# A change to a kernel

A Trainium2 kernel in Tile. Each change is traced through the code before it is run; then its result is given, and at the end why.

## The inputs

From the reference program:

~~~python
D_MODEL = 1024
BATCH = 1
SEQ = 1024
DEPTH = 2
CTX_LEN = 256
GRID_W = 64
D_RWKV = D_MODEL // 2
RWKV_HEAD = 64
N_RWKV_HEADS = D_RWKV // RWKV_HEAD
LORA_W = 64
LORA_A = 64
LORA_G = 128
N_DIR = 2
RWKV_COLS = 3 * D_RWKV + N_DIR * LORA_W + N_DIR * LORA_A + LORA_G
N_MLA_HEADS = 8
QK_NOPE = 64
QK_ROPE = 32
QK_DIM = QK_NOPE + QK_ROPE
V_HEAD = 64
Q_LORA = 384
KV_LORA = 256
MLA_COLS = Q_LORA + KV_LORA + QK_ROPE
IN_COLS = RWKV_COLS + MLA_COLS
D_MIX = D_RWKV + N_MLA_HEADS * V_HEAD
D_FF = 2816
CONV_W = 3
Q_BLOCK = 128
ROPE_BASE = 10000.0
DEEPNORM_ALPHA = (2 * DEPTH) ** 0.25
DEEPNORM_BETA = (8 * DEPTH) ** -0.25
LN_EPS = 1e-5
RMS_EPS = 1e-6
GN_EPS = 64e-5
kernel_name = "hymba_rwkv7_mla_convffn_deepnorm_dit"
F32 = jnp.float32
~~~

The reference program's inputs, by name, type and shape:

~~~text
x: float32 [1, 1024, 1024]
c: float32 [1, 1024]
ctx: float32 [1, 256, 1024]
c_ctx: float32 [1024]
w_ada: float32 [2, 1024, 6144]
b_ada: float32 [2, 6144]
w_in: float32 [2, 1024, 2592]
rwkv_conv: float32 [2, 3, 1920]
w0: float32 [2, 2, 512]
w_b: float32 [2, 2, 64, 512]
a0: float32 [2, 2, 512]
a_b: float32 [2, 2, 64, 512]
g_b: float32 [2, 128, 512]
k_k: float32 [2, 512]
k_a: float32 [2, 512]
r_k: float32 [2, 8, 64]
gn_g: float32 [2, 512]
gn_b: float32 [2, 512]
q_norm_g: float32 [2, 384]
w_uq: float32 [2, 384, 768]
kv_norm_g: float32 [2, 256]
w_ukv: float32 [2, 256, 1024]
w_o: float32 [2, 1024, 1024]
ln1_g: float32 [2, 1024]
ln1_b: float32 [2, 1024]
w_up: float32 [2, 1024, 5632]
ffn_conv_w: float32 [2, 3, 5632]
ffn_conv_b: float32 [2, 5632]
w_down: float32 [2, 2816, 1024]
ln2_g: float32 [2, 1024]
ln2_b: float32 [2, 1024]
~~~

## The kernel

This version passes the check below. Parts that the changes do not touch are left out, as marked.

~~~python
import math
from contextlib import ExitStack
import concourse.bass as bass
import concourse.tile as tile
from concourse import mybir
F32 = mybir.dt.float32
F32R = mybir.dt.float32r
AF = mybir.ActivationFunctionType
ALU = mybir.AluOpType
AX = mybir.AxisListType
PSUM = bass.MemoryType.PSUM
DRAM = bass.MemoryType.DRAM
DEPTH = 2
NLAT = 1024
NCTX = 256
NTOK = NLAT + NCTX
D = 1024
KT = 8
H = 8
NP = 4
# ... lines 21 to 23 left out
RMS_EPS = 1e-6
GN_EPS = 64e-5
QK_SCALE = 96 ** -0.5
C0 = math.exp(-0.5)
SEGS = [(0, 512), (512, 512), (1024, 256)]
CUTS = [(0,), (1,), (2,)]
PV_CONV = 0
PV_W0 = 45
PV_A0 = 53
PV_KK = 61
PV_KA = 65
PV_RK = 69
PV_GNG = 73
PV_GNB = 77
PV_QN = 81
PV_KVN = 84
# ... lines 40 to 42 left out
PV_BA = 294
PV_N = 342
# ... lines 45 to 47 left out
CO_LE = 320
CO_REV = 384
CO_I32 = 448
CO_SEL = 480
CO_ONE = 482
# ... lines 53 to 59 stand in the diff
    return ap.to_broadcast(shape)
def segs_of(need_ctx):
    return SEGS if need_ctx else SEGS[:2]
class Kern:
    def __init__(self, tc, a, out, dbg=None):
# ... lines 65 to 68 left out
    def run(self):
        tc, nc, a = self.tc, self.nc, self.a
        with ExitStack() as st:
            dp = st.enter_context(tc.tile_pool(name="dram", bufs=1, space=DRAM))
            cp = st.enter_context(tc.tile_pool(name="const", bufs=1, reuse_waits="tile"))
            self.cst = cp.tile([128, CO_N], F32, name="cst")
            nc.sync.dma_start(out=self.cst, in_=a["consts"])
            self.ident = self.cst[:, CO_ID:CO_ID + 128]
            self.mhalf = cp.tile([128, 16], F32, name="mhalf")
            nc.vector.memset(self.mhalf, -0.5)
            self.mods = [dp.tile([2, 6, D], F32, name=f"mods{l}") for l in range(DEPTH)]
            self.xres = [dp.tile([NTOK, D], F32, name=f"xres{i}") for i in range(3)]
            self.bkD = [dp.tile([2, 2, NP, 128, NTOK], F32, name=f"bkD{l}") for l in range(DEPTH)]
            self.kkD = [dp.tile([2, 2, NP, 128, NTOK], F32, name=f"kkD{l}") for l in range(DEPTH)]
            self.vtD = [dp.tile([2, NTOK // 128, 128, NP, 128], F32, name=f"vtD{l}") for l in range(DEPTH)]
# ... lines 84 to 88 left out
            self.gD = [dp.tile([NP, 128, NTOK], F32, name=f"gD{l}") for l in range(DEPTH)]
            self.boD = [dp.tile([NP, 128, NTOK], F32, name=f"boD{l}") for l in range(DEPTH)]
# ... lines 91 to 98 left out
            with tc.tile_pool(name="uT0", bufs=1, reuse_waits="tile") as up:
# ... lines 100 to 104 left out
            with tc.tile_pool(name="uT1", bufs=1, reuse_waits="tile") as up:
# ... lines 106 to 111 left out
            with tc.tile_pool(name="uT2", bufs=1, reuse_waits="tile") as up:
# ... lines 113 to 118 left out
    def mod_setup(self, st, bufs, pp):
        tc, nc, a = self.tc, self.nc, self.a
        M = self.M = Ctx()
        M.p = st.enter_context(tc.tile_pool(name="mod", bufs=bufs, reuse_waits="tile"))
        M.pp = pp
        cc = M.p.tile([128, 8, 2], F32, name="cc", bufs=1)
        nc.sync.dma_start(out=cc, in_=a["cc"])
        M.sc = M.p.tile([128, 8, 32], F32, name="sc", bufs=1)
        nc.gpsimd.memset(M.sc, 0.0)
        nc.scalar.activation(M.sc[:, :, 0:2], cc, AF.Silu)
    def mod_tile(self):
        return self.M.p.tile([128, 4, 256], F32, name="wt", tag="wt", bufs=5)
# ... lines 131 to 164 stand in the diff
    def fold(self, l, which, lp, n):
        nc = self.nc
        g, b = [bc(self.pv[lp][:, None, PV_LN + 8 * j:PV_LN + 8 * j + 8], [128, 2, 8]) for j in (2 * n, 2 * n + 1)]
        sh, sc = self.msc[l][:, which], self.msc[l][:, which + 1]
        t = self.msc[l][:, 4]
        nc.vector.tensor_tensor(t, sc, b, op=ALU.mult)
        nc.vector.tensor_tensor(sh, sh, t, op=ALU.add)
        nc.vector.tensor_tensor(sc, sc, g, op=ALU.mult)
    def make_u(self, y, t, l, which, p, pp, eng, uf_bufs=2, dve=False, halves=(0, 1)):
# ... lines 174 to 176 left out
        for hf in halves:
# ... lines 178 to 183 left out
            for j in range(4):
                k = 4 * hf + j
                sh, sc = [self.msc[l][:, which + m, r, k:k + 1] for m in range(2)]
# ... lines 187 to 192 left out
    def first_u(self, p, pp, pj):
        nc, a = self.nc, self.a
        def tile(name, n):
            return p.tile([128, NTOK], F32, name=name, tag="t", bufs=9)[:, :n]
        def load(t):
            x = tile("xt", D)
            nc.sync.dma_start(out=x, in_=self.residual(0, t))
            return x
        k4 = lambda t: t[:, :1024].rearrange("p (k n) -> p k n", k=4)
        spare = [lambda tag=f"{nm}{i}": k4(p.tile([128, NTOK], F32R, name="wt", tag=tag).bitcast(F32))
                 for i in range(3) for nm in ("lh", "ll")]
# ... lines 204 to 210 stand in the diff
                    self.make_u(xt[t], t, 0, 0, p, pp, nc.gpsimd, 2, True, (0,))
        for t in range(10):
            self.make_u(xt[t] if t < 4 else load(t), t, 0, 0, p, pp, nc.gpsimd, 2, True, (1,) if t < 4 else (0, 1))
    def split_w(self, src, n, p):
        nc = self.nc
# ... lines 216 to 222 stand in the diff
            lo = p.tile([128, 512], F32R, name="wlo", tag="wlo")
            nc.vector.tensor_tensor(lo[:, :m], raw[:, :m], hi[:, :m], op=ALU.subtract)
            w.append((hi, lo))
        return w
# ... lines 227 to 238 stand in the diff
        w = [pv[:, wcol + j:wcol + j + 1] for j in range(3)]
        nc.scalar.activation(o[:, f:t], ps[:, f:t], AF.Identity, scale=w[1], bias=0.0 if bias is None else bias)
        for b, e in ((0, NLAT), (NLAT, NTOK)):
            b1, e1 = max(f, b + 1), min(t, e)
            if b1 < e1:
                nc.vector.scalar_tensor_tensor(o[:, b1:e1], ps[:, b1 - 1:e1 - 1], w[0], o[:, b1:e1], op0=ALU.mult, op1=ALU.add)
            b1, e1 = max(f, b), min(t, e - 1)
            if b1 < e1:
                nc.vector.scalar_tensor_tensor(o[:, b1:e1], ps[:, b1 + 1:e1 + 1], w[2], o[:, b1:e1], op0=ALU.mult, op1=ALU.add)
    def in_proj(self, l, up):
# ... lines 249 to 279 stand in the diff
                        h = p.tile([128, NTOK], F32R, name="lh", tag=f"lh{i}")
                        lo = p.tile([128, NTOK], F32R, name="ll", tag=f"ll{i}")
                        nc.scalar.activation(h[:, :n], ps[:, :n], AF.Copy, scale=g)
# ... lines 283 to 298 stand in the diff
                    for t in range(n // 128):
                        nc.tensor.matmul(ps[:, t * 128:(t + 1) * 128], bc(rs[:, t:t + 1], [128, 128]), self.ident,
                                         start=True, stop=True)
                    rb = tmp("rb")
                    nc.scalar.activation(rb[:, :n], ps[:, :n], AF.Copy, scale=scale)
                    return rb
                def times(ps, rb, n):
# ... lines 306 to 316 stand in the diff
                nc.gpsimd.tensor_tensor(kr[:, :NLAT], kr[:, :NLAT], kx[:, :NLAT], op=ALU.add)
                nc.sync.dma_start(out=self.krD[l], in_=kr)
# ... lines 319 to 329 stand in the diff
                    n = 0
                    for k in range(2):
                        for c_, w_ in ((ch, 0), (ch, 1), (cl, 0)):
                            nc.tensor.matmul(ps, c_[k][s][:, o:o + 128], w[k][w_], start=n == 0, stop=n == 5)
                            n += 1
# ... lines 335 to 391 stand in the diff
            nc.gpsimd.memset(rst[:, 0::64], 0.0)
            wb = p.tile([128, 512], F32, name="wb", tag="wb")
            nc.sync.dma_start(out=wb, in_=a["w_b"][l])
            ab = p.tile([128, 512], F32, name="ab", tag="ab")
            nc.sync.dma_start(out=ab, in_=a["a_b"][l])
            hb = p.tile([128, 16], F32, name="hb", tag="hb")
            nc.vector.tensor_scalar(hb, pv[:, PV_W0:PV_W0 + 16], 0.5, None, op0=ALU.mult)
# ... lines 399 to 516 stand in the diff
        self.wo = [None] * 8
        for k in range(N_EARLY - 1, -1, -1):
            self.wo[k] = [wp.tile([128, D], F32R, name=f"{nm}{k}") for nm in ("lo", "hi")][::-1]
        with self.tc.tile_pool(name=f"or{l}", bufs=2, side="right", reuse_waits="tile") as p:
            for k in range(N_EARLY):
                self.split_wo(l, k, p, "raw")
    def split_wo(self, l, k, p, tag):
        nc = self.nc
        hi, lo = self.wo[k]
        for o in (0, 512):
            cols = slice(o, o + 512)
            raw = p.tile([128, 512], F32, name="raw", tag=tag)
# ... lines 529 to 531 left out
    def mixer(self, l, wst):
        tc = self.tc
        with ExitStack() as st:
            R = self.R = Ctx()
            R.pp = st.enter_context(tc.tile_pool(name=f"Rp{l}", bufs=2, space=PSUM, reuse_waits="tile"))
            R.pq = st.enter_context(tc.tile_pool(name=f"Rq{l}", bufs=1, space=PSUM, reuse_waits="tile"))
            self.attn_setup(l, st)
            self.rwkv_setup(l, st)
            need_ctx = l < DEPTH - 1
# ... lines 541 to 563 left out
    def rwkv_setup(self, l, st):
        tc, nc = self.tc, self.nc
        R = self.R
        R.p = st.enter_context(tc.tile_pool(name=f"R{l}", bufs=1, reuse_waits="tile"))
        R.sr = ExitStack()
        R.pr = R.sr.enter_context(tc.tile_pool(name=f"Q{l}", bufs=1, side="right", reuse_waits="tile"))
        R.eps = R.p.tile([128, 1], F32, name="eps")
        nc.gpsimd.memset(R.eps, GN_EPS)
        R.st = {}
# ... lines 573 to 582 left out
        nc, R, p, pp, pv = self.nc, self.R, self.R.p, self.R.pp, self.pv[l]
# ... lines 584 to 590 left out
        sq = tile("sq", "kb")
# ... lines 592 to 594 left out
        nc.scalar.activation(sq, var, AF.Ln, bias=R.eps, scale=1.0 / 64)
        nc.scalar.activation(sq, sq, AF.Exp, scale=-0.5)
        nc.gpsimd.tensor_tensor(y, y, bc(pv[:, None, PV_GNG:PV_GNG + 4, None], [128, 2, NP, 64]), op=ALU.mult)
        nc.vector.tensor_tensor(y, y, sq, op=ALU.mult)
# ... lines 599 to 603 left out
    def rwkv_prep(self, l, i):
        nc = self.nc
        R = self.R
        p, pp, cst = R.pr, R.pp, self.cst
        need_ctx = l < DEPTH - 1
        AB = p.tile([128, 16, 64], F32, name="AB", tag="AB", bufs=2)
        half = [slice(0, 64), slice(64, 128)]
# ... lines 611 to 661 left out
    def rwkv_inv(self, l, i, AB):
        nc = self.nc
        R = self.R
        p, pp, cst = R.pr, R.pp, self.cst
# ... lines 666 to 680 left out
            tmp = p.tile([128, 152], F32, name="tmp", tag="tmp")
# ... lines 682 to 694 left out
        pp, cst = R.pp, self.cst
        AB, TD = R.inv
        X = R.X[i % 2]
        ps = R.pq.tile([128, 16, 32], F32, name="p1", tag="q")
# ... lines 699 to 704 left out
        ps = R.pq.tile([128, 16, 32], F32, name="p2", tag="q")
# ... lines 706 to 714 left out
        p, pp = R.p, R.pq
        X = R.X[i % 2]
        half = [slice(0, 64), slice(64, 128)]
# ... lines 718 to 727 left out
        ps = psum()
# ... lines 729 to 733 left out
        ps = psum()
# ... lines 735 to 779 left out
    def attn_setup(self, l, st):
# ... lines 781 to 783 left out
        A.p = st.enter_context(tc.tile_pool(name=f"A{l}", bufs=1, reuse_waits="tile"))
        A.ps = st.enter_context(tc.tile_pool(name=f"As{l}", bufs=1, space=PSUM, reuse_waits="tile"))
        A.pp = st.enter_context(tc.tile_pool(name=f"Ap{l}", bufs=1, space=PSUM, reuse_waits="tile"))
# ... lines 787 to 793 left out
                raw = p.tile([128, NTOK], F32, name="raw", tag="P", bufs=3)[0:96]
                nc.sync.dma_start(out=raw[0:64], in_=self.kD[l][2 * h + e])
                nc.sync.dma_start(out=raw[64:96], in_=self.krD[l])
                k = p.tile([96, 2, NTOK], F32R, name="ka", tag=f"ka{e}")
# ... lines 798 to 802 left out
        raw = p.tile([96, 2, 128], F32, name="qr", tag="qr", bufs=2)
# ... lines 804 to 808 left out
        k0 = key_segs[0][0]
        nk = NTOK - k0
# ... lines 811 to 847 left out
        half = [slice(0, 64), slice(64, 128)]
# ... lines 849 to 888 left out
        stt = p.tile([128, 2, 6], F32, name="bn", tag="bn", bufs=2)
# ... lines 890 to 903 left out
    def out_proj(self, l, up, wst):
        tc, nc, a = self.tc, self.nc, self.a
        need_ctx = l < DEPTH - 1
        self.alloc_u(up)
        with ExitStack() as st:
            p = st.enter_context(tc.tile_pool(name=f"op{l}", bufs=2, reuse_waits="tile"))
            pp = st.enter_context(tc.tile_pool(name=f"opp{l}", bufs=2, space=PSUM, side="right", reuse_waits="tile"))
            wp = wst.enter_context(tc.tile_pool(name=f"ox{l}", bufs=1, side="right", reuse_waits="tile"))
# ... lines 912 to 921 left out
                self.wo[k] = [wp.tile([128, D], F32R, name=f"{nm}{k}") for nm in ("lo", "hi")][::-1]
# ... lines 923 to 944 left out
                    ps = pp.tile([128, 512], F32, name="ps", tag="ps")
# ... lines 946 to 957 left out
    def ffn(self, l, up):
        tc, nc, a = self.tc, self.nc, self.a
        last = l == DEPTH - 1
        nt = 8 if last else 10
        segs = (0, 1) if last else (0, 1, 2)
        n = nt * 128
        pv = self.pv[l]
        ng = FF_T // 2
        with ExitStack() as st:
            ap = st.enter_context(tc.tile_pool(name=f"fa{l}", bufs=1, reuse_waits="tile"))
            acc = [ap.tile([128, D], F32, name=f"acc{t}") for t in range(nt)]
            fp = st.enter_context(tc.tile_pool(name=f"ff{l}", bufs=1, reuse_waits="tile"))
            pd = st.enter_context(tc.tile_pool(name=f"ffd{l}", bufs=2, space=PSUM, side="right", reuse_waits="tile"))
# ... lines 971 to 981 left out
                        raw = p.tile([128, 512], F32, name="raw", tag="raw", bufs=2)
# ... lines 983 to 985 left out
                        lo = p.tile([128, 512], F32R, name="lo", tag="ulo", bufs=3 if last else 2)
# ... lines 987 to 1013 left out
                    raw = fp.tile([128, 512], F32, name="raw", tag="raw")
# ... lines 1015 to 1019 left out
                    lo = fp.tile([128, 512], F32R, name="lo", tag="dlo", bufs=8)
# ... lines 1021 to 1039 left out
            with ExitStack() as s2:
                p = s2.enter_context(tc.tile_pool(name=f"fu{l}", bufs=1, reuse_waits="tile"))
                pj = s2.enter_context(tc.tile_pool(name=f"ffp{l}", bufs=2, space=PSUM, reuse_waits="tile"))
# ... lines 1043 to 1051 left out
            p = st.enter_context(tc.tile_pool(name=f"fl{l}", bufs=2, reuse_waits="tile"))
            pp = st.enter_context(tc.tile_pool(name=f"flp{l}", bufs=2, space=PSUM, side="right", reuse_waits="tile"))
# ... lines 1054 to 1080 left out
    L = DEPTH
# ... lines 1082 to 1089 left out
    x1, x2 = base + np.arange(0, 32, 2), base + np.arange(1, 32, 2)
    cols = np.concatenate([np.arange(base), np.tile(np.concatenate([x1, x2, x2, x1]), 2)])
# ... lines 1092 to 1096 left out
    pv = [
        feat(f["rwkv_conv"], 3).reshape(L, 128, -1),
        feat(f["w0"], 2).transpose(0, 1, 3, 2).reshape(L, 128, -1),
        feat(f["a0"], 2).transpose(0, 1, 3, 2).reshape(L, 128, -1),
        feat(f["k_k"], 1).reshape(L, 128, -1),
        feat(f["k_a"], 1).reshape(L, 128, -1),
# ... lines 1103 to 1146 left out
    col = np.tile(np.arange(64, dtype=np.float32), rows)
# ... lines 1148 to 1150 left out
    r["rope"] = np.stack([np.tile(cos, (8, 1)), np.tile(sin, (8, 1)), np.tile(np.concatenate([-sin, sin]), (4, 1))])
# ... lines 1152 to 1168 left out
~~~

## The check

Each version is built for the chip and then run in the instruction-level simulator with its race detector on. The run must end, and the outputs must be finite and agree with the reference within bounds. A version can fail by a data race, a semaphore race, a deadlock, NaN or inf, wrong values, a read of memory that it has not written, or a refusal by the build. The simulator fills memory that was never written with NaN and refuses most reads of bytes that still belong to an earlier tile. Tile gives a tile its slot at its first write; tiles of one tag take their slots in the order in which the code first writes them, while other ready work may be reordered; a deadlock over slots is found when the kernel is built.

## Change 1, to the kernel above

~~~diff
--- before.py
+++ after.py
@@ -53,7 +53,8 @@
 CO_H0 = 483
 CO_N = 486
 N_EARLY = 7
-NT = 13
+NT = 12
+NS = 5
 class Ctx:
     pass
 def bc(ap, shape):
@@ -131,34 +132,40 @@
     def modulation(self, l, ch, wtile=None, pj=None):
         nc, a, M = self.nc, self.a, self.M
         cols = slice(ch * 256, (ch + 1) * 256)
-        wt = []
-        for k4 in range(2):
-            w = (wtile or self.mod_tile)()
-            nc.sync.dma_start(out=w, in_=a["w_ada"][l, ch, :, 4 * k4:4 * k4 + 4])
-            wt.append(w)
-        ps = M.pp.tile([128, 512], F32, name="ps", tag="sm")
-        for k in range(8):
-            r = 32 * (k % 4)
-            nc.tensor.matmul(ps[r:r + 32, :256], M.sc[:, k, :], wt[k // 4][:, k % 4, :], start=k < 4, stop=k >= 4)
-        ev = M.p.tile([128, 256], F32, name="ev", tag="ev", bufs=2)
-        nc.vector.tensor_copy(ev, ps[:, :256])
-        sel = self.cst[:, CO_SEL:CO_SEL + 2]
-        s = ch // 4
-        pt = pj.tile([128, 1536], F32, name="pt", tag="pj") if pj else M.pp.tile([128, 512], F32, name="pt", tag="sm")
-        if s in (2, 5):
-            mt = M.p.tile([2, 256], F32, name="mt", tag="mt", bufs=2)
-            nc.sync.dma_start(out=mt, in_=a["b_ada"][l:l + 1, cols].to_broadcast([2, 256]))
-            nc.tensor.matmul(pt[0:2, :256], sel, ev, start=True, stop=True)
-            nc.vector.tensor_tensor(mt, pt[0:2, :256], mt, op=ALU.add)
-            nc.sync.dma_start(out=self.mods[l].rearrange("r s d -> r (s d)")[:, cols], in_=mt)
-            return
-        for i in range(2):
-            nc.tensor.matmul(pt[:, 2 * i:2 * i + 2], ev[:, i * 128:(i + 1) * 128], sel, start=True, stop=True)
-        k = 2 * (ch % 4)
-        dst = self.msc[l][:, s - s // 3, :, k:k + 2]
-        b = bc(self.pv[l][:, None, PV_BA + 2 * ch:PV_BA + 2 * ch + 2], [128, 2, 2])
-        nc.vector.scalar_tensor_tensor(dst, pt[:, 0:4].rearrange("p (k r) -> p r k", r=2), float(s in (1, 4)), b,
-                                       op0=ALU.add, op1=ALU.add)
+        wt, evs = [], []
+        def loads():
+            for k4 in range(2):
+                w = (wtile or self.mod_tile)()
+                nc.sync.dma_start(out=w, in_=a["w_ada"][l, ch, :, 4 * k4:4 * k4 + 4])
+                wt.append(w)
+        def sums():
+            ps = M.pp.tile([128, 512], F32, name="ps", tag="sm")
+            for k in range(8):
+                r = 32 * (k % 4)
+                nc.tensor.matmul(ps[r:r + 32, :256], M.sc[:, k, :], wt[k // 4][:, k % 4, :], start=k < 4, stop=k >= 4)
+            ev = M.p.tile([128, 256], F32, name="ev", tag="ev", bufs=2)
+            nc.vector.tensor_copy(ev, ps[:, :256])
+            evs.append(ev)
+        def results():
+            ev = evs[0]
+            sel = self.cst[:, CO_SEL:CO_SEL + 2]
+            s = ch // 4
+            pt = pj.tile([128, 1536], F32, name="pt", tag="pj") if pj else M.pp.tile([128, 512], F32, name="pt", tag="sm")
+            if s in (2, 5):
+                mt = M.p.tile([2, 256], F32, name="mt", tag="mt", bufs=2)
+                nc.sync.dma_start(out=mt, in_=a["b_ada"][l:l + 1, cols].to_broadcast([2, 256]))
+                nc.tensor.matmul(pt[0:2, :256], sel, ev, start=True, stop=True)
+                nc.vector.tensor_tensor(mt, pt[0:2, :256], mt, op=ALU.add)
+                nc.sync.dma_start(out=self.mods[l].rearrange("r s d -> r (s d)")[:, cols], in_=mt)
+                return
+            for i in range(2):
+                nc.tensor.matmul(pt[:, 2 * i:2 * i + 2], ev[:, i * 128:(i + 1) * 128], sel, start=True, stop=True)
+            k = 2 * (ch % 4)
+            dst = self.msc[l][:, s - s // 3, :, k:k + 2]
+            b = bc(self.pv[l][:, None, PV_BA + 2 * ch:PV_BA + 2 * ch + 2], [128, 2, 2])
+            nc.vector.scalar_tensor_tensor(dst, pt[:, 0:4].rearrange("p (k r) -> p r k", r=2), float(s in (1, 4)), b,
+                                           op0=ALU.add, op1=ALU.add)
+        return loads, sums, results
     def alloc_u(self, up):
         self.U = [[up.tile([128, KT, n], F32R, name=f"u{hl}{s}", tag=f"u{hl}{s}") for hl in range(2)] for s, (_, n) in enumerate(SEGS)]
         self.uh, self.ul = [[[self.U[s][hl][:, k] for s in range(3)] for k in range(KT)] for hl in range(2)]
@@ -204,7 +211,8 @@
         spare += 5 * [self.mod_tile] + 5 * [lambda: k4(tile("wt", NTOK))]
         xt = []
         for i, ch in enumerate((0, 4, 1, 5, 2, 6, 3, 7)):
-            self.modulation(0, ch, lambda: spare.pop(0)(), pj)
+            for step in self.modulation(0, ch, lambda: spare.pop(0)(), pj):
+                step()
             if i == 3:
                 xt = [load(t) for t in range(4)]
                 for t in range(4):
@@ -216,7 +224,7 @@
         w = []
         for o in range(0, n, 512):
             m = min(512, n - o)
-            raw = p.tile([128, 512], F32, name="raw", tag="raw")
+            raw = p.tile([128, 512], F32, name="raw", tag="raw", bufs=3)
             nc.sync.dma_start(out=raw[:, :m], in_=src[:, o:o + m])
             hi = p.tile([128, 512], F32R, name="whi", tag="whi")
             nc.scalar.activation(hi[:, :m], raw[:, :m], AF.Copy)
@@ -227,12 +235,19 @@
     def project(self, ps, w, uh, ul, segs):
         nc = self.nc
         nk = len(uh)
+        gaps = sum(-(-nk // 4) if SEGS[s][1] > 256 else 1 for s in segs)
         for s in segs:
             o, n = SEGS[s]
             for k in range(nk):
                 wh, wl = [x[:, (k % 4) * 128:(k % 4 + 1) * 128] for x in w[k // 4]]
                 for j, (ww, u) in enumerate(((wh, uh), (wh, ul), (wl, uh))):
                     nc.tensor.matmul(ps[:, o:o + n], ww, u[k][s], start=k == 0 and j == 0, stop=k == nk - 1 and j == 2)
+                if k == nk - 1 or (k % 4 == 3 and n > 256):
+                    self.between(-(-len(self.queue) // gaps))
+                    gaps -= 1
+    def between(self, n):
+        for _ in range(min(n, len(self.queue))):
+            self.queue.pop(0)()
     def conv(self, o, ps, wcol, pv, nctx, bias=None, part=None):
         nc = self.nc
         f, t = part or (0, NTOK if nctx else NLAT)
@@ -249,31 +264,59 @@
         tc, nc, a = self.tc, self.nc, self.a
         need_ctx = l < DEPTH - 1
         pv = self.pv[l]
+        segs = (0, 1, 2) if need_ctx else (0, 1)
+        nr = NTOK if need_ctx else NLAT
+        ALL = (0, 1, 2)
+        queue = self.queue = []
         with ExitStack() as st:
-            wp = st.enter_context(tc.tile_pool(name=f"iw{l}", bufs=3, side="right", reuse_waits="tile"))
+            wp = st.enter_context(tc.tile_pool(name=f"iw{l}", bufs=4, side="right", reuse_waits="tile"))
             pj = st.enter_context(tc.tile_pool(name=f"ipj{l}", bufs=2, space=PSUM, reuse_waits="tile"))
             sm = st.enter_context(tc.tile_pool(name=f"ism{l}", bufs=2, space=PSUM, reuse_waits="tile"))
-            todo = []
             if l == 0:
                 self.alloc_u(up)
-                self.mod_setup(st, 2, sm)
-                todo = [(0, ch) for ch in range(8, 24)] + [(1, ch) for ch in range(24)]
-            def col(j, segs):
-                w = self.split_w(a["w_in"][l, j], D, wp)
+            lp = st.enter_context(tc.tile_pool(name=f"il{l}", bufs=1, reuse_waits="tile"))
+            lw, la = [lp.tile([128, NTOK], F32, name=nm) for nm in ("lw", "la")]
+            ws = [a["w_in"][l, j] for j in (18, 19, 20)] + [a["w_uk"][l, j] for j in range(NP)] + [a["w_uv"][l]]
+            ws += [a["w_in"][l, j] for j in (15, 16, 17, 12, 13)] + [a["w_uq"][l, j] for j in range(6)]
+            for q in range(NP):
+                ws += [a["w_in"][l, j] for j in ([4 + q, q, 14, 8 + q] if q == NP - 1 else [4 + q, q, 8 + q])]
+            ws.append(a["g_b"][l])
+            ahead = []
+            def weights():
+                for _ in range(2 - len(ahead)):
+                    if ws:
+                        w = ws.pop(0)
+                        ahead.append(self.split_w(w, w.shape[-1], wp))
+                return ahead.pop(0)
+            def col(segs):
+                w = weights()
                 ps = pj.tile([128, 1536], F32, name="pj", tag="pj")
                 self.project(ps, w, self.uh, self.ul, segs)
                 return ps
-            with tc.tile_pool(name=f"iq{l}", bufs=1, reuse_waits="tile") as p:
+            with ExitStack() as s2:
+                if l == 0:
+                    self.mod_setup(s2, 2, sm)
+                p = s2.enter_context(tc.tile_pool(name=f"iq{l}", bufs=1, reuse_waits="tile"))
                 def tmp(name, dt=F32, rows=128):
                     return p.tile([rows, NTOK], dt, name=name, tag="t", bufs=9)
                 if l == 0:
                     self.first_u(p, sm, pj)
-                def latent(js, gcol, segs, n):
-                    nt, m = n // 128, len(js)
+                todo = [(0, ch) for ch in range(8, 24)] + [(1, ch) for ch in range(24)] if l == 0 else []
+                mods = [self.modulation(*m) for m in todo]
+                steps = [m[0] for m in mods[:2]]
+                for i, m in enumerate(mods):
+                    steps += [m[1]] + [x[0] for x in mods[i + 2:i + 3]] + [m[2]]
+                share = -(-len(steps) // 17)
+                def some():
+                    queue.extend(steps[:share])
+                    del steps[:share]
+                def latent(nj, gcol, segs, n):
+                    nt = n // 128
                     hs, ls = [], []
-                    ssp = sm.tile([128, 512], F32, name="ssp", tag="sm")
-                    for i, j in enumerate(js):
-                        ps = col(j, segs)
+                    ss = p.tile([128, 16], F32, name="ss", tag="ss", bufs=2)
+                    for i in range(nj):
+                        some()
+                        ps = col(segs)
                         g = pv[:, gcol + i:gcol + i + 1]
                         sq = tmp("sq")
                         nc.scalar.activation(sq[:, :n], ps[:, :n], AF.Square)
@@ -283,16 +326,21 @@
                         nc.vector.scalar_tensor_tensor(lo[:, :n], ps[:, :n], g, h[:, :n], op0=ALU.mult, op1=ALU.subtract)
                         hs.append([h[:, o:o + k] for o, k in SEGS])
                         ls.append([lo[:, o:o + k] for o, k in SEGS])
-                        for t in range(nt):
-                            nc.tensor.matmul(ssp[:, i * nt + t:i * nt + t + 1], sq[:, t * 128:(t + 1) * 128],
-                                             self.cst[:, CO_ONE:CO_ONE + 1], start=True, stop=True)
-                    ss = p.tile([128, 32], F32, name="ss", tag="ss")
-                    nc.vector.tensor_copy(ss[:, :m * nt], ssp[:, :m * nt])
-                    for i in range(1, m):
-                        nc.vector.tensor_tensor(ss[:, :nt], ss[:, :nt], ss[:, i * nt:(i + 1) * nt], op=ALU.add)
-                    nc.vector.tensor_scalar(ss[:, :nt], ss[:, :nt], 1.0 / (128 * m), RMS_EPS, op0=ALU.mult, op1=ALU.add)
+                        def sums(i=i, sq=sq):
+                            ssp = sm.tile([128, 512], F32, name="ssp", tag="sm")
+                            for t in range(nt):
+                                nc.tensor.matmul(ssp[:, t:t + 1], sq[:, t * 128:(t + 1) * 128], self.cst[:, CO_ONE:CO_ONE + 1],
+                                                 start=True, stop=True)
+                            if i:
+                                nc.vector.tensor_tensor(ss[:, :nt], ss[:, :nt], ssp[:, :nt], op=ALU.add)
+                            else:
+                                nc.vector.tensor_copy(ss[:, :nt], ssp[:, :nt])
+                        queue.append(sums)
                     rs = p.tile([128, 16], F32, name="rs", tag="rs", bufs=2)
-                    nc.gpsimd.tensor_tensor(rs[:, :nt], ss[:, :nt], self.mhalf[:, :nt], op=ALU.pow)
+                    def root():
+                        nc.vector.tensor_scalar(ss[:, :nt], ss[:, :nt], 1.0 / (128 * nj), RMS_EPS, op0=ALU.mult, op1=ALU.add)
+                        nc.gpsimd.tensor_tensor(rs[:, :nt], ss[:, :nt], self.mhalf[:, :nt], op=ALU.pow)
+                    queue.append(root)
                     return hs, ls, rs
                 def along(rs, n, scale=1.0):
                     ps = pj.tile([128, 1536], F32, name="rbp", tag="pj")
@@ -306,11 +354,12 @@
                     t = tmp("tm")
                     nc.vector.tensor_tensor(t[:, :n], ps[:, :n], rb[:, :n], op=ALU.mult)
                     return t
-                ch, cl, rs = latent((18, 19), PV_KVN, (0, 1, 2), NTOK)
+                ch, cl, rs = latent(2, PV_KVN, ALL, NTOK)
                 kr, kx = tmp("kr", rows=32), tmp("kx", rows=32)
                 nc.sync.dma_start(out=kr[:, :NLAT], in_=a["rope"][0, 0:32])
                 nc.sync.dma_start(out=kx[:, :NLAT], in_=a["rope"][2, 0:32])
-                ps = col(20, (0, 1, 2))
+                some()
+                ps = col(ALL)
                 nc.vector.tensor_tensor(kx[:, :NLAT], ps[32:64, :NLAT], kx[:, :NLAT], op=ALU.mult)
                 nc.vector.tensor_tensor(kr[:, :NLAT], ps[0:32, :NLAT], kr[:, :NLAT], op=ALU.mult)
                 nc.scalar.activation(kr[:, NLAT:], ps[0:32, NLAT:NTOK], AF.Copy)
@@ -319,11 +368,12 @@
                 rb = along(rs, NTOK)
                 kd = self.kD[l]
                 for pr in range(NP):
-                    w = self.split_w(a["w_uk"][l, pr], 256, wp)
+                    w = weights()
                     ps = pj.tile([128, 1536], F32, name="pj", tag="pj")
-                    self.project(ps, w, ch, cl, (0, 1, 2))
+                    some()
+                    self.project(ps, w, ch, cl, ALL)
                     nc.sync.dma_start(out=kd[2 * pr:2 * pr + 2].rearrange("h r t -> (h r) t"), in_=times(ps, rb, NTOK))
-                w = self.split_w(a["w_uv"][l], 1024, wp)
+                w = weights()
                 for t in range(NTOK // 128):
                     s, o = (t // 4, (t % 4) * 128)
                     ps = sm.tile([128, 512], F32, name="vps", tag="sm")
@@ -335,57 +385,47 @@
                     v = tmp("v")[:, :512]
                     nc.scalar.activation(v, ps, AF.Copy, scale=rs[:, t:t + 1])
                     nc.sync.dma_start(out=self.vD[l][t], in_=v)
-                segs = (0, 1, 2) if need_ctx else (0, 1)
-                nq = NTOK if need_ctx else NLAT
                 qd = self.qD[l]
-                ch, cl, rs = latent((15, 16, 17), PV_QN, segs, nq)
-                def queries():
-                    rb = along(rs, nq, -QK_SCALE)
-                    xs = []
-                    for j in range(6):
-                        w = self.split_w(a["w_uq"][l, j], 384, wp)
-                        ps = pj.tile([128, 1536], F32, name="pj", tag="pj")
-                        self.project(ps, w, ch, cl, segs)
-                        t = times(ps, rb, nq)
-                        if j < 4:
-                            nc.sync.dma_start(out=qd[2 * j:2 * j + 2, 0:64, :nq], in_=t[:, :nq])
-                        else:
-                            xs.append(t)
-                    x1, x2 = xs
-                    cosT, sinT, t = tmp("cosT"), tmp("sinT"), tmp("t2")
-                    L = slice(0, NLAT)
-                    nc.sync.dma_start(out=cosT[:, L], in_=a["rope"][0])
-                    nc.sync.dma_start(out=sinT[:, L], in_=a["rope"][1])
-                    nc.gpsimd.tensor_tensor(t[:, L], x1[:, L], sinT[:, L], op=ALU.mult)
-                    nc.vector.tensor_tensor(x1[:, L], x1[:, L], cosT[:, L], op=ALU.mult)
-                    nc.vector.tensor_tensor(sinT[:, L], x2[:, L], sinT[:, L], op=ALU.mult)
-                    nc.vector.tensor_tensor(x1[:, L], x1[:, L], sinT[:, L], op=ALU.subtract)
-                    nc.gpsimd.tensor_tensor(x2[:, L], x2[:, L], cosT[:, L], op=ALU.mult)
-                    nc.vector.tensor_tensor(x2[:, L], x2[:, L], t[:, L], op=ALU.add)
-                    for i, o in enumerate((x1, x2)):
-                        nc.sync.dma_start(out=qd[:, 64 + 16 * i:80 + 16 * i, :nq], in_=o[:, :nq])
-                queries()
+                ch, cl, rs = latent(3, PV_QN, segs, nr)
+                for j, (x, f) in enumerate(((lw, AF.Tanh), (la, AF.Copy))):
+                    some()
+                    ps = col(ALL)
+                    o = tmp("o")
+                    self.conv(o, ps, PV_CONV + 3 * (12 + j), pv, True)
+                    nc.scalar.activation(x, o, f)
+                cosT, sinT = tmp("cosT"), tmp("sinT")
+                L = slice(0, NLAT)
+                nc.sync.dma_start(out=cosT[:, L], in_=a["rope"][0])
+                nc.sync.dma_start(out=sinT[:, L], in_=a["rope"][1])
+                rb = along(rs, nr, -QK_SCALE)
+                xs = []
+                for j in range(6):
+                    w = weights()
+                    ps = pj.tile([128, 1536], F32, name="pj", tag="pj")
+                    some()
+                    self.project(ps, w, ch, cl, segs)
+                    t = times(ps, rb, nr)
+                    if j < 4:
+                        nc.sync.dma_start(out=qd[2 * j:2 * j + 2, 0:64, :nr], in_=t[:, :nr])
+                    else:
+                        xs.append(t)
+                self.between(len(queue))
+                x1, x2 = xs
+                t = tmp("t2")
+                nc.vector.tensor_tensor(t[:, L], x1[:, L], sinT[:, L], op=ALU.mult)
+                nc.vector.tensor_tensor(x1[:, L], x1[:, L], cosT[:, L], op=ALU.mult)
+                nc.vector.tensor_tensor(sinT[:, L], x2[:, L], sinT[:, L], op=ALU.mult)
+                nc.vector.tensor_tensor(x1[:, L], x1[:, L], sinT[:, L], op=ALU.subtract)
+                nc.vector.tensor_tensor(x2[:, L], x2[:, L], cosT[:, L], op=ALU.mult)
+                nc.vector.tensor_tensor(x2[:, L], x2[:, L], t[:, L], op=ALU.add)
+                for i, o in enumerate((x1, x2)):
+                    nc.sync.dma_start(out=qd[:, 64 + 16 * i:80 + 16 * i, :nr], in_=o[:, :nr])
             p = st.enter_context(tc.tile_pool(name=f"ip{l}", bufs=1, reuse_waits="tile"))
             def tmp(name, dt=F32):
-                return p.tile([128, NTOK], dt, name=name, tag="t", bufs=NT)
-            def gates(o, n):
-                nc.scalar.activation(o[:, :n], o[:, :n], AF.Tanh, scale=0.5)
-                nc.gpsimd.tensor_scalar(o[:, :n], o[:, :n], 0.5, 0.5, op0=ALU.mult, op1=ALU.add)
-                h, lo = tmp("gh", F32R), tmp("gl", F32R)
-                nc.scalar.activation(h[:, :n], o[:, :n], AF.Copy)
-                nc.vector.tensor_tensor(lo[:, :n], o[:, :n], h[:, :n], op=ALU.subtract)
-                w = self.split_w(a["g_b"][l], 512, wp)
-                parts = [[[x[:, so:so + sn] for so, sn in SEGS]] for x in (h, lo)]
-                for q in range(NP):
-                    ps = pj.tile([128, 1536], F32, name="pj", tag="pj")
-                    wq = [[x[:, q * 128:(q + 1) * 128] for x in w[0]]]
-                    self.project(ps, wq, *parts, range(3 if need_ctx else 2))
-                    g = tmp("g")
-                    nc.scalar.activation(g[:, :n], ps[:, :n], AF.Copy)
-                    nc.sync.dma_start(out=self.gD[l][q, :, :n], in_=g[:, :n])
+                short = name in ("kx", "rx", "oc", "ocr", "vt")
+                return p.tile([128, NTOK], dt, name=name, tag="s" if short else "t", bufs=NS if short else NT)
             half = [slice(0, 64), slice(64, 128)]
             chunks = lambda t: t.rearrange("p (c t) -> p c t", t=64)
-            nr = NTOK if need_ctx else NLAT
             blk = self.cst[:, CO_BLK:CO_BLK + 128]
             rst = p.tile([128, NTOK // 2], F32, name="rst", tag="rst")
             nc.gpsimd.memset(rst, 1.0)
@@ -399,118 +439,148 @@
             ka = p.tile([128, 8], F32, name="ka", tag="ka")
             nc.vector.tensor_scalar(ka[:, 0:4], pv[:, PV_KA:PV_KA + 4], 0.5, None, op0=ALU.mult)
             nc.vector.tensor_scalar(ka[:, 4:8], pv[:, PV_KA:PV_KA + 4], -0.5, 1.0, op0=ALU.mult, op1=ALU.add)
-            lw, la = [p.tile([128, NTOK], F32, name=nm, tag=nm) for nm in ("lw", "la")]
             E = [p.tile([128, NTOK // 64, 65], F32, name=f"E{d}", tag=f"E{d}") for d in range(2)]
             for d in range(2):
                 nc.gpsimd.memset(E[d][:, :, 0:1], 1.0)
-            made = iter(range(15))
-            def column(j, full=True):
-                n = NTOK if full else NLAT
-                ps = col(j, (0, 1, 2) if full else (0, 1))
-                i = next(made)
-                for m in todo[len(todo) * i // 15:len(todo) * (i + 1) // 15]:
-                    self.modulation(*m)
-                o = tmp("o")
-                self.conv(o, ps, PV_CONV + 3 * j, pv, full)
-                return o[:, :n]
             def blocks(x, n, use):
-                for so, sn in SEGS[:3 if n > NLAT else 2]:
+                def one(so, sn):
                     ps = sm.tile([128, 512], F32, name="bs", tag="sm")
                     nc.tensor.matmul(ps[:, :sn], blk, x[:, so:so + sn], start=True, stop=True)
                     use(ps[:, :sn], slice(so, so + sn))
-            def key(q):
-                o = column(4 + q)
-                kcol = pv[:, PV_KK + q:PV_KK + q + 1]
-                sq = tmp("sq")
+                return [lambda s=s: one(*s) for s in SEGS[:3 if n > NLAT else 2]]
+            def key(c, q):
+                o, kcol = c["k"], pv[:, PV_KK + q:PV_KK + q + 1]
+                sq = c["kk"] = tmp("sq")
                 nc.scalar.activation(sq, o, AF.Square, scale=kcol)
-                blocks(sq, NTOK, lambda ps, s: nc.vector.tensor_scalar(sq[:, s], ps, 1e-24, None, op0=ALU.max))
-                nc.scalar.activation(sq, sq, AF.Ln)
-                nc.scalar.activation(sq, sq, AF.Exp, scale=-0.5)
-                nc.vector.scalar_tensor_tensor(sq, o, kcol, sq, op0=ALU.mult, op1=ALU.mult)
-                return o, sq
-            def value(q):
-                o = column(8 + q)
-                oc = tmp("oc")
-                blocks(o, NTOK, lambda ps, s: nc.vector.scalar_tensor_tensor(oc[:, s], ps, -1.0 / 64, o[:, s], op0=ALU.mult,
-                                                                             op1=ALU.add))
-                ocr = tmp("ocr")
-                nc.scalar.activation(ocr, oc[:, ::-1], AF.Copy)
-                for d, x in enumerate((oc, ocr)):
-                    vt = tmp("vt")
-                    for t in range(0, NTOK // 128, 4):
-                        m = min(4, NTOK // 128 - t)
-                        ps = sm.tile([128, 512], F32, name="vtp", tag="sm")
-                        for k in range(m):
-                            nc.tensor.transpose(ps[:, k * 128:(k + 1) * 128], x[:, (t + k) * 128:(t + k + 1) * 128], self.ident)
-                        nc.scalar.activation(vt[:, t * 128:(t + m) * 128], ps[:, :m * 128], AF.Copy)
-                    nc.sync.dma_start(out=self.vtD[l][d, :, :, q].rearrange("s p f -> p s f"),
-                                      in_=vt.rearrange("p (s f) -> p s f", f=128))
-                return o
-            def lora(w, x, bcol, q, d):
-                t = tmp("lt")
-                b = bcol + 4 * d + q
-                for so, sn in SEGS:
-                    ps = sm.tile([128, 512], F32, name="lo", tag="sm")
-                    nc.tensor.matmul(ps[:, :sn], w[half[d], q * 128:(q + 1) * 128], x[half[d], so:so + sn], start=True, stop=True)
-                    dst = t[:, NTOK - so - sn:NTOK - so] if d else t[:, so:so + sn]
-                    nc.scalar.activation(dst, ps[:, sn - 1::-1] if d else ps[:, :sn], AF.Tanh, bias=hb[:, b:b + 1], scale=0.5)
-                return t
-            def operands(q, d, k, kk, r):
-                rv = (lambda t: t[:, ::-1]) if d else (lambda t: t)
-                Ls, ta = lora(wb, lw, 0, q, d), lora(ab, la, 8, q, d)
-                nc.scalar.activation(Ls, Ls, AF.Copy, scale=0.5, bias=0.5)
-                for t in (0, NTOK // 2):
+                ss = blocks(sq, NTOK, lambda ps, s: nc.vector.tensor_scalar(sq[:, s], ps, 1e-24, None, op0=ALU.max))
+                return ss + [lambda: nc.scalar.activation(sq, sq, AF.Ln),
+                             lambda: nc.scalar.activation(sq, sq, AF.Exp, scale=-0.5),
+                             lambda: nc.vector.scalar_tensor_tensor(sq, o, kcol, sq, op0=ALU.mult, op1=ALU.mult)]
+            def value(c, q):
+                o, oc = c["v"], tmp("oc")
+                mu = blocks(o, NTOK, lambda ps, s: nc.vector.scalar_tensor_tensor(oc[:, s], ps, -1.0 / 64, o[:, s], op0=ALU.mult,
+                                                                                  op1=ALU.add))
+                ocr, vts = tmp("ocr"), {}
+                def part(d, t):
+                    x = ocr if d else oc
+                    if t == 0:
+                        vts[d] = tmp("vt")
+                    m = min(4, NTOK // 128 - t)
+                    ps = sm.tile([128, 512], F32, name="vtp", tag="sm")
+                    for k in range(m):
+                        nc.tensor.transpose(ps[:, k * 128:(k + 1) * 128], x[:, (t + k) * 128:(t + k + 1) * 128], self.ident)
+                    nc.scalar.activation(vts[d][:, t * 128:(t + m) * 128], ps[:, :m * 128], AF.Copy)
+                    if t == 8:
+                        nc.sync.dma_start(out=self.vtD[l][d, :, :, q].rearrange("s p f -> p s f"),
+                                          in_=vts[d].rearrange("p (s f) -> p s f", f=128))
+                return mu + [lambda: nc.scalar.activation(ocr, oc[:, ::-1], AF.Copy)] + \
+                    [lambda d=d, t=t: part(d, t) for d in range(2) for t in (0, 4, 8)]
+            def ranks(c, q, d):
+                out = []
+                for nm, w, x, bcol in (("L", wb, lw, 0), ("a", ab, la, 8)):
+                    b = bcol + 4 * d + q
+                    def one(so, sn, nm=nm, w=w, x=x, b=b):
+                        if so == 0:
+                            c[nm, d] = tmp("lt")
+                        t = c[nm, d]
+                        ps = sm.tile([128, 512], F32, name="lo", tag="sm")
+                        nc.tensor.matmul(ps[:, :sn], w[half[d], q * 128:(q + 1) * 128], x[half[d], so:so + sn], start=True, stop=True)
+                        dst = t[:, NTOK - so - sn:NTOK - so] if d else t[:, so:so + sn]
+                        nc.scalar.activation(dst, ps[:, sn - 1::-1] if d else ps[:, :sn], AF.Tanh, bias=hb[:, b:b + 1], scale=0.5)
+                    out += [lambda s=s, one=one: one(*s) for s in SEGS]
+                def scan(t):
+                    Ls = c["L", d]
+                    if t == 0:
+                        nc.scalar.activation(Ls, Ls, AF.Copy, scale=0.5, bias=0.5)
                     s = slice(t, t + NTOK // 2)
                     nc.vector.tensor_tensor_scan(Ls[:, s], rst, Ls[:, s], 0.0, op0=ALU.mult, op1=ALU.add)
-                nc.scalar.activation(E[d][:, :, 1:65], chunks(Ls), AF.Exp, scale=-C0)
-                nc.scalar.activation(Ls, Ls, AF.Exp, scale=C0)
-                for f, t, n in ((0, 0, 20),) if d else ((16, 0, 4), (0, 4, 16)):
-                    nc.scalar.activation(self.pc[l][:, t:t + n, d, q], E[d][:, f:f + n, 64], AF.Copy)
-                kd = tmp("kd")
-                nc.scalar.activation(kd, ta, AF.Identity, scale=ka[:, q:q + 1], bias=ka[:, 4 + q:5 + q])
-                o = tmp("kx")
-                nc.vector.tensor_tensor(chunks(o), chunks(rv(kk)), E[d][:, :, 0:64], op=ALU.mult)
-                nc.sync.dma_start(out=self.kkD[l][d, 0, q], in_=o)
-                nc.vector.scalar_tensor_tensor(ta, ta, 1.0, rv(kk), op0=ALU.add, op1=ALU.mult)
-                nc.vector.tensor_tensor(kd, kd, rv(k), op=ALU.mult)
-                o = tmp("rx")[:, :nr]
-                Er = E[d][:, ::-1, 64:0:-1] if d else E[d][:, :, 1:65]
-                nc.vector.tensor_tensor(chunks(o), chunks(r), Er[:, :nr // 64], op=ALU.mult)
-                nc.sync.dma_start(out=self.kkD[l][d, 1, q, :, :nr], in_=o)
-                nc.vector.scalar_tensor_tensor(ta, ta, 0.5, Ls, op0=ALU.mult, op1=ALU.mult)
-                nc.sync.dma_start(out=self.bkD[l][d, 1, q], in_=ta)
-                nc.vector.tensor_tensor(Ls, kd, Ls, op=ALU.mult)
-                nc.sync.dma_start(out=self.bkD[l][d, 0, q], in_=Ls)
-                return kd
-            def bonus(q, kds, r, v):
-                kb, k1 = kds[0][:, :nr], kds[1][:, ::-1][:, :nr]
-                nc.vector.tensor_tensor(kb, kb, k1, op=ALU.add)
-                nc.vector.scalar_tensor_tensor(kb, kb, pv[:, PV_RK + q:PV_RK + q + 1], r, op0=ALU.mult, op1=ALU.mult)
-                return kb
-            def bonus2(q, kb, v):
-                blocks(kb, nr, lambda ps, s: nc.vector.tensor_tensor(kb[:, s], ps, v[:, s], op=ALU.mult))
-                nc.scalar.activation(kb, kb, AF.Identity, bias=pv[:, PV_GNB + q:PV_GNB + q + 1])
-                nc.sync.dma_start(out=self.boD[l][q, :, :nr], in_=kb)
-            nc.scalar.activation(lw, column(12), AF.Tanh)
-            nc.scalar.activation(la, column(13), AF.Copy)
-            old = None
-            for q in range(NP + 1):
-                if q < NP:
-                    k, kk = key(q)
+                def decay():
+                    Ls = c["L", d]
+                    nc.scalar.activation(E[d][:, :, 1:65], chunks(Ls), AF.Exp, scale=-C0)
+                    nc.scalar.activation(Ls, Ls, AF.Exp, scale=C0)
+                    for f, t, n in ((0, 0, 20),) if d else ((16, 0, 4), (0, 4, 16)):
+                        nc.scalar.activation(self.pc[l][:, t:t + n, d, q], E[d][:, f:f + n, 64], AF.Copy)
+                def keys():
+                    kd = c["kd", d] = tmp("kd")
+                    nc.scalar.activation(kd, c["a", d], AF.Identity, scale=ka[:, q:q + 1], bias=ka[:, 4 + q:5 + q])
+                return out[:3] + [lambda: scan(0)] + out[3:5] + [lambda: scan(NTOK // 2)] + out[5:] + [decay, keys]
+            def operands(c, q, d):
+                rv = (lambda t: t[:, ::-1]) if d else (lambda t: t)
+                k, kk, r, Ls, ta, kd = c["k"], c["kk"], c["r"], c["L", d], c["a", d], c["kd", d]
+                tt, stt = nc.vector.tensor_tensor, nc.vector.scalar_tensor_tensor
+                def kx():
+                    o = tmp("kx")
+                    tt(chunks(o), chunks(rv(kk)), E[d][:, :, 0:64], op=ALU.mult)
+                    nc.sync.dma_start(out=self.kkD[l][d, 0, q], in_=o)
+                def rx():
+                    o = tmp("rx")[:, :nr]
+                    Er = E[d][:, ::-1, 64:0:-1] if d else E[d][:, :, 1:65]
+                    tt(chunks(o), chunks(r), Er[:, :nr // 64], op=ALU.mult)
+                    nc.sync.dma_start(out=self.kkD[l][d, 1, q, :, :nr], in_=o)
+                def b2():
+                    stt(ta, ta, 0.5, Ls, op0=ALU.mult, op1=ALU.mult)
+                    nc.sync.dma_start(out=self.bkD[l][d, 1, q], in_=ta)
+                def k2():
+                    tt(Ls, kd, Ls, op=ALU.mult)
+                    nc.sync.dma_start(out=self.bkD[l][d, 0, q], in_=Ls)
+                return [kx, rx, lambda: tt(kd, kd, rv(k), op=ALU.mult), k2,
+                        lambda: stt(ta, ta, 1.0, rv(kk), op0=ALU.add, op1=ALU.mult), b2]
+            def bonus(c, q):
+                kb, k1 = c["kd", 0][:, :nr], c["kd", 1][:, ::-1][:, :nr]
+                return [lambda: nc.vector.tensor_tensor(kb, kb, k1, op=ALU.add),
+                        lambda: nc.vector.scalar_tensor_tensor(kb, kb, pv[:, PV_RK + q:PV_RK + q + 1], c["r"],
+                                                               op0=ALU.mult, op1=ALU.mult)]
+            def bonus2(c, q):
+                kb = c["kd", 0][:, :nr]
+                def out():
+                    nc.scalar.activation(kb, kb, AF.Identity, bias=pv[:, PV_GNB + q:PV_GNB + q + 1])
+                    nc.sync.dma_start(out=self.boD[l][q, :, :nr], in_=kb)
+                return blocks(kb, nr, lambda ps, s: nc.vector.tensor_tensor(kb[:, s], ps, c["v"][:, s], op=ALU.mult)) + [out]
+            def weave(x, y):
+                r = [((i + 0.5) / len(v), j, f) for j, v in enumerate((x, y)) for i, f in enumerate(v)]
+                return [f for _, _, f in sorted(r, key=lambda e: e[:2])]
+            def convolved(j, ps, full):
+                o = tmp("o")
+                self.conv(o, ps, PV_CONV + 3 * j, pv, full)
+                return o[:, :NTOK if full else NLAT]
+            old = ps = None
+            for q in range(NP):
+                c = {}
+                if old:
+                    old["v"] = convolved(8 + q - 1, ps, True)
+                    queue += weave(operands(old, q - 1, 1) + bonus(old, q - 1), value(old, q - 1))
                 else:
-                    og = column(14, need_ctx)
-                if old:
-                    q0, k0, kk0, v0, r0, kd0 = old
-                    kb = bonus(q0, [kd0, operands(q0, 1, k0, kk0, r0)], r0, v0)
-                if q == NP:
-                    gates(og, nr)
-                    bonus2(q0, kb, v0)
-                    break
-                v = value(q)
-                if old:
-                    bonus2(q0, kb, v0)
-                r = column(q, need_ctx)
-                old = q, k, kk, v, r, operands(q, 0, k, kk, r)
+                    queue += ranks(c, q, 0)
+                ps = col(ALL)
+                c["k"] = convolved(4 + q, ps, True)
+                queue += weave(bonus2(old, q - 1) + ranks(c, q, 0), key(c, q)) if old else key(c, q)
+                ps = col(segs)
+                c["r"] = convolved(q, ps, need_ctx)
+                queue += weave(operands(c, q, 0), ranks(c, q, 1))
+                if q == NP - 1:
+                    ps = col(segs)
+                    og = convolved(14, ps, need_ctx)
+                    nc.scalar.activation(og, og, AF.Tanh, scale=0.5)
+                    nc.scalar.activation(og, og, AF.Copy, scale=0.5, bias=0.5)
+                    gh, gl = tmp("gh", F32R)[:, :nr], tmp("gl", F32R)[:, :nr]
+                    nc.scalar.activation(gh, og, AF.Copy)
+                    nc.vector.tensor_tensor(gl, og, gh, op=ALU.subtract)
+                ps = col(ALL)
+                old = c
+            old["v"] = convolved(8 + NP - 1, ps, True)
+            rest = weave(operands(old, q, 1) + bonus(old, q), value(old, q)) + bonus2(old, q)
+            w = weights()
+            parts = [[[x[:, so:so + sn] for so, sn in SEGS[:len(segs)]]] for x in (gh, gl)]
+            for i in range(NP):
+                queue += rest[:8]
+                del rest[:8]
+                ps = pj.tile([128, 1536], F32, name="pj", tag="pj")
+                wq = [[x[:, i * 128:(i + 1) * 128] for x in w[0]]]
+                self.project(ps, wq, *parts, segs)
+                g = tmp("g")
+                nc.scalar.activation(g[:, :nr], ps[:, :nr], AF.Copy)
+                nc.sync.dma_start(out=self.gD[l][i, :, :nr], in_=g[:, :nr])
+            assert not rest and not queue
     def load_wo(self, l, st):
         nc = self.nc
         wp = st.enter_context(self.tc.tile_pool(name=f"ow{l}", bufs=1, side="right", reuse_waits="tile"))
~~~

### Trace

1. The hunks in order:
- Constants: `NT` 13 to 12, new `NS = 5`.
- `modulation`: split into `loads`, `sums`, `results` closures. Touches tags `wt`, `ev`, `mt`, PSUM tag `sm`.
- `first_u`: runs the three steps at once.
- `split_w`: `raw` gets `bufs=3`.
- `project`: new `gaps` count; `between` pops closures from `self.queue` between matmuls.
- `in_proj`, first part: `iw` pool 3 to 4 buffers, new pool `il` with `lw`, `la`, weight list `ws` with one-ahead `weights()`, mod pool moved into `s2`.
- `latent`: per-column `sums`, then `root`, queued.
- Queries inlined; columns 12 and 13 moved before them.
- `ip` pool: tag `t` (12) and new tag `s` (5); gates inlined.
- Key, value, ranks, operands and bonus become lists of closures merged by `weave`; a new q loop and a tail over `rest`.

2. Weights. Does the order of `ws` match consumption? List: 18, 19, 20, uk 0-3, uv, 15, 16, 17, 12, 13, uq 0-5, then 4+q, q, 8+q, with 14 after q=3's r column, then `g_b`. Calls: `latent(2)` takes 18, 19; `col(ALL)` 20; four uk; uv; `latent(3)`; two `col(ALL)`; six uq; each q takes key, r, value, and q=3 takes 7, 3, 14, 11; the last `weights()` is `g_b`. They match. A D-wide weight has two pieces, so the one in use plus the one ahead take 4 `whi` and 4 `wlo` slots of 4. The third weight waits for the first one's matmuls, which come earlier in the code. Closed.

3. Does `project` drain the queue? For segments (0,1,2) with nk=8: `gaps` = 2+2+1 = 5, and `between` is called at k=3 and 7 of segments 0 and 1, and at k=7 of segment 2: five calls. With nk=2, 3 or 1 there is one call per segment. At the last call `gaps` is 1, so `between(len(self.queue))` empties it. No division by zero. A closure between accumulating matmuls writes tag `sm`, never the open `pj` banks, so `first_mm` there clears bits of another bank; the Trainium skill's PSUM page limits the zero region to one bank. Closed.

4. `root` before `along`? The last `sums` and `root` of the first latent are queued before `col(ALL)` for 20, which drains them; `along(rs, NTOK)` follows. For the second latent columns 12 and 13 come before `along`. `rs` and `ss` are therefore written before they are read. Each `ssp` is filled and read inside one closure.

5. Modulation: 40 entries give 2 + 40 + 38 + 40 = 120 steps; `share` = 8; `some()` is called 2+1+4+3+2+6 = 18 times, and 15 suffice. The order is loads0, loads1, sums0, loads2, results0, so `evs[0]` exists before `results`, and `wt` holds at most 4 tiles with later readers against 5 slots. All of it ends before `s2` closes the mod pool; for l=1 `steps` is empty and `share` is 0.

6. Tag `t`, 12 slots. Does a first write need a slot that only later code frees? On entering iteration q≥1: k, kk, r, kd0, L1, a1, kd1 live (7), v makes 8. The key column's closures finish `operands(old, q-1, 1)` and `bonus`, leaving kd0 and v. New k, kk bring it to 4; after `bonus2`, 2, and L0, a0, kd0 make 5. r, L1, a1, kd1 peak at 8 and end at 7. At q=3 og, gh, gl make 10, and og dies; v makes 10; the first `g` at most 11. Below 12. Tag `s`: oc, ocr, one vt and a kx or rx make 4 of 5. No cycle over slots.

7. Space in the `ip` phase, in bytes per partition. Before, l=0: U 81920, iw 18432, mod 25664, t 66560, rst/wb/ab/hb/ka 6752, E 10400, lw/la 10240: 219968. After: 81920 + 22528 + 10240 + 61440 + 25600 + 6752 + 10400 = 218880, less than a sum that fitted. The `iq` phase at l=0 is 81920 + 22528 + 10240 + 25664 + 76800 + 256 = 217408 plus whatever `make_u` allocates; those lines are left out, so that total cannot be formed. The pools open at l=1 are also left out.

8. Names in the dictionary. `operands(c, q, d)` reads `c["L", d]`, `c["a", d]`, `c["kd", d]` when it is called. For d=0 the call follows the r column, which drained `ranks(c, q, 0)` (for q=0 the key column did). For d=1 it follows column 8+q or 14, which drained `ranks(c, q, 1)`. `c["v"]` is set before `value` and `bonus2`. Loop variables are bound by defaults. `E[d]`: `decay` for d rewrites it only after the earlier `operands` of that d were drained. Closed.

9. Order inside `ranks`: three L segments, `scan(0)` with its scaling of all of `Ls`, two a segments, `scan(NTOK // 2)`, the last a segment, `decay`, `keys`. `Ls` then holds exp(C0·sum), and `keys` reads `c["a", d]` before anything changes it. Same arithmetic as before.

10. Order inside `operands`. The old code ran `ta = (ta+1)*kk`, `kd *= k`, then `stt(ta, ta, 0.5, Ls)` and its store, and last `tensor_tensor(Ls, kd, Ls)`. The new list is `[kx, rx, lambda: tt(kd, kd, rv(k), ...), k2, lambda: stt(ta, ta, 1.0, rv(kk), ...), b2]`. Is `Ls` still intact when `b2` reads it? `k2` runs `tt(Ls, kd, Ls, op=ALU.mult)`, which overwrites `Ls` in place with kd·Ls. Two entries later `b2` runs `stt(ta, ta, 0.5, Ls, op0=ALU.mult, op1=ALU.mult)`.

11. Can `weave` swap them back? Each entry's key is `(i + 0.5) / len(v)`, rising with i inside one list, so `k2` (i=3) always precedes `b2` (i=5), and Tile keeps the write-then-read dependency on `Ls` as traced. By hand for one element: let the decay factor be e, kd·k be K, a the tanh and κ the normalised key. Old: 0.5·(a+1)·κ·e goes to `bkD[l][d, 1, q]`. New: 0.5·(a+1)·κ·K·e. The extra factor K is the processed key, a value that varies by channel and token, not 1. It happens for every q, both d and both layers. `bkD[l][d, 0, q]` is still K·e and right.

12. Could the factor be harmless or produce a non-finite value? `bkD[l][d, 1]` is one of the scaled operand arrays handed through DRAM; its consumer lines are left out. All factors written are finite products, and nothing printed divides by them. A distortion of a whole operand in both directions and all heads is far more than rounding.

13. The tail: `rest` has 8 + 10 + 4 = 22 entries (21 when `nr` is 1024); four projects take up to 8 each, so `assert not rest and not queue` holds. `gh`, `gl` are cut to `:nr` and `parts` uses `SEGS[:len(segs)]`, which fits. The gates' `Copy` with immediate scale and bias is legal on ScalarE.

14. Weighing. Slots, queue draining, PSUM banks and names close. The one certain fault is the in-place `k2` ahead of `b2`: properly ordered, with no race and no unwritten read, but with the wrong operand on every schedule. An `iq` space refusal would come earlier but is only possible, since `make_u`'s tiles are unprinted. Overflow through the recurrence is less likely than finite disagreement. The forecast is finite, wrong outputs.

Verdict before the run: it gives wrong values (chance of passing: 2 in 100).

### Result

The version produced NaN or inf.

~~~text
NonfiniteError: q_5477 has 43 nonfinite elements, 0.06561279296875%
~~~

## Trying a fix

Step 10 found it: `k2` overwrites `Ls` before `b2` reads it. The 43 nonfinite elements of `q_5477`, 0.0656% of 65536, are likely the recurrence overflowing on that extra factor, which step 12 underrated. The repair must run `b2` first, and `k2` last.

~~~diff
--- before.py
+++ after.py
@@ -524,6 +524,6 @@
                     tt(Ls, kd, Ls, op=ALU.mult)
                     nc.sync.dma_start(out=self.bkD[l][d, 0, q], in_=Ls)
-                return [kx, rx, lambda: tt(kd, kd, rv(k), op=ALU.mult), k2,
-                        lambda: stt(ta, ta, 1.0, rv(kk), op0=ALU.add, op1=ALU.mult), b2]
+                return [kx, rx, lambda: tt(kd, kd, rv(k), op=ALU.mult),
+                        lambda: stt(ta, ta, 1.0, rv(kk), op0=ALU.add, op1=ALU.mult), b2, k2]
             def bonus(c, q):
                 kb, k1 = c["kd", 0][:, :nr], c["kd", 1][:, ::-1][:, :nr]
~~~

`b2` now reads the decay factor intact, and `k2` still precedes `bonus`, which rewrites `kd`. The list keeps six entries, so the weaving, the 22 entries of `rest` and the queue counts stand. `ta` ends one entry earlier and `Ls` two later, with the same tiles live at each peak. The build got as far as the run, so space and slots held; the remaining risk is a second fault behind the overflow, and it looks small. Chance of passing: 90 in 100.

The patched version passed the check.

The run confirms that `b2` ahead of `k2` cures the fault; the patched version was not run on a chip. The cause marked overflow in the left-out consumers as likely, a guess that the run does not trace. In the forecast, "`Ls` two later" is false: `b2` used `Ls` in the sixth entry, as `k2` now does. The sentence that the repair "must run `b2` first, and `k2` last" is too strict: `b2` must read `Ls` before `k2` overwrites it, but `k2` need not be the last entry.

## Why change 1 failed

Program order over an in-place overwrite decides the case, and the code states it. Each reader of the old `Ls` must stand before `k2`, because Tile orders accesses as traced and cannot know which value was meant. Before the change the straight code of `operands` ran the product into `ta` and its store before it overwrote `Ls`. A chip would compute the same wrong operand, so it would be harmed.

The trace in hindsight. Steps 10 and 11 reached the real lines and the extra factor K. Step 12 went wrong in what it drew from "All factors written are finite products, and nothing printed divides by them." That sentence holds for the printed lines, but the step took finite stored operands to mean finite results and never asked what a recurrence does with them. Step 14 did weigh overflow, with "Overflow through the recurrence is less likely than finite disagreement," but ranked it too low, and its forecast of finite outputs was false.

The printed code gave warning. K is not normalised, whereas κ is, through `sq`'s Ln and Exp. Inside a 64-token chunk e is exp of `C0` times a running sum of sigmoids, so it can approach exp(38.8). The names `rwkv_inv` and `R.inv` suggest an inverse, and the check lists NaN or inf beside wrong values, so growth there can be reported first.

The counts of steps 5 and 13 and the byte sums of step 7 hold on a recount. The trace named no second fault, and the patched version's pass showed none; the space question of step 7 did not become a refusal.

To carry over. When straight code becomes lists of closures, check for each in-place write that every reader of the old value comes earlier in the order in which the closures run, in whichever list it stands. If a wrong factor then enters an inverse or a recurrence, ask whether it can overflow on the way before forecasting finite wrong values.
